# A change to a kernel

A Trainium2 kernel in raw Bass. Each change is traced through the code before it is run; then its result is given, and at the end why.

## The inputs

From the reference program:

~~~python
D_MODEL = 1024
BATCH = 1
SEQ = 256
DEPTH = 2
GRID_W = 64
CTX_LEN = 256
HEAD_DIM = 64
A_HEADS = 8
A_KV_HEADS = 2
A_GROUP = A_HEADS // A_KV_HEADS
B_HEADS = 4
C_GROUPS = 4
C_GROUP_DIM = 64
C_WIDTH = C_GROUPS * C_GROUP_DIM
POOL_WINDOWS = (2, 4, 8, 16)
NA_WIN_ROWS = 8
NA_WIN_COLS = 16
Q_BLOCK = 128
ROPE_THETA = 10000.0
AXIS_ROPE_DIM = HEAD_DIM // 2
N_BRANCHES = 3
D_FF = 2816
N_EXPERTS = 8
TOP_K = 2
D_FF_EXPERT = 3584
N_DENSE_LAYERS = (DEPTH + 1) // 2
N_MOE_LAYERS = DEPTH // 2
EPS = 1e-6
A_Q = A_HEADS * HEAD_DIM
A_KV = A_KV_HEADS * HEAD_DIM
B_W = B_HEADS * HEAD_DIM
IN_SPLITS = (A_Q, A_KV, A_KV, B_W, B_W, B_W, C_WIDTH, N_BRANCHES * D_MODEL)
IN_COLS = sum(IN_SPLITS)
kernel_name = "hybrid_parallel_gqa_natten_pool_moe_diffusion"
_drawn_inputs = setup_inputs
def setup_inputs(seed: int = 0) -> dict:
    key = jax.random.key(seed)
    ks = jax.random.split(key, 32)
    f32 = jnp.float32
    D = D_MODEL
    def nrm(k, shape, scale):
        return jax.random.normal(k, shape, f32) * scale
    return {
        "x": nrm(ks[0], (BATCH, SEQ, D), 1.0),
        "c": nrm(ks[1], (BATCH, D), 1.0),
        "ctx": nrm(ks[2], (BATCH, CTX_LEN, D), 1.0),
        "c_ctx": nrm(ks[3], (D,), 1.0),
        "w_mod": nrm(ks[4], (DEPTH, D, 6 * D), 0.5 * D ** -0.5),
        "b_mod": nrm(ks[5], (DEPTH, 6 * D), 0.02),
        "norm1_g": 1.0 + nrm(ks[6], (DEPTH, D), 0.02),
        "norm2_g": 1.0 + nrm(ks[7], (DEPTH, D), 0.02),
        "w_in": nrm(ks[8], (DEPTH, D, IN_COLS), D ** -0.5),
        "q_norm_g": 1.0 + nrm(ks[9], (DEPTH, HEAD_DIM), 0.02),
        "k_norm_g": 1.0 + nrm(ks[10], (DEPTH, HEAD_DIM), 0.02),
        "na_rel_bias": nrm(ks[11], (DEPTH, B_HEADS, 2 * NA_WIN_ROWS - 1, 2 * NA_WIN_COLS - 1), 0.5),
        "pool_w": nrm(ks[12], (DEPTH, C_GROUPS, C_GROUP_DIM, C_GROUP_DIM), C_GROUP_DIM ** -0.5),
        "pool_scale": 1.0 + nrm(ks[13], (DEPTH, C_WIDTH), 0.1),
        "w_branch_a": nrm(ks[14], (DEPTH, A_Q, D), A_Q ** -0.5),
        "w_branch_b": nrm(ks[15], (DEPTH, B_W, D), B_W ** -0.5),
        "w_branch_c": nrm(ks[16], (DEPTH, C_WIDTH, D), C_WIDTH ** -0.5),
        "w_out": nrm(ks[17], (DEPTH, D, D), D ** -0.5),
        "ffn_w1": nrm(ks[18], (N_DENSE_LAYERS, D, D_FF), D ** -0.5),
        "ffn_w3": nrm(ks[19], (N_DENSE_LAYERS, D, D_FF), D ** -0.5),
        "ffn_w2": nrm(ks[20], (N_DENSE_LAYERS, D_FF, D), D_FF ** -0.5),
        "router_w": nrm(ks[21], (N_MOE_LAYERS, D, N_EXPERTS), D ** -0.5),
        "router_b": nrm(ks[22], (N_MOE_LAYERS, N_EXPERTS), 0.01),
        "moe_w1": nrm(ks[23], (N_MOE_LAYERS, N_EXPERTS, D, D_FF_EXPERT), D ** -0.5),
        "moe_w3": nrm(ks[24], (N_MOE_LAYERS, N_EXPERTS, D, D_FF_EXPERT), D ** -0.5),
        "moe_w2": nrm(ks[25], (N_MOE_LAYERS, N_EXPERTS, D_FF_EXPERT, D), D_FF_EXPERT ** -0.5),
        "final_g": 1.0 + nrm(ks[26], (D,), 0.02),
    }
def setup_inputs(seed=0):
    import zlib
    import numpy as np
    out = dict(_drawn_inputs(seed))
    spreads = {}
    factors = {'norm1_g': 7.039,
     'norm2_g': 3.814,
     'q_norm_g': 8.0,
     'k_norm_g': 8.0,
     'na_rel_bias': 5.724,
     'router_b': 4.63,
     'final_g': 2.79}
    for name, (base, spread) in spreads.items():
        noise = np.random.default_rng([zlib.crc32(name.encode()), seed]).standard_normal(out[name].shape)
        drawn = base * np.exp(spread * noise) if base else spread * noise
        out[name] = __import__('jax').numpy.asarray(drawn.astype(out[name].dtype))
    for name, factor in factors.items():
        out[name] = (out[name] * factor).astype(out[name].dtype)
    return out
~~~

## The kernel

This version passes the check below. Parts that the changes do not touch are left out, as marked.

~~~python
from contextlib import ExitStack
import numpy as np
import concourse.bass as bass
from concourse import mybir
F32 = mybir.dt.float32
F32R = mybir.dt.float32r
I32 = mybir.dt.int32
ALU = mybir.AluOpType
ACT = mybir.ActivationFunctionType
AX = mybir.AxisListType.X
P = 128
D = 1024
DC = D // P
S = 256
T = 2 * S
CTX, LAT = 0, 1
DEPTH = 2
HD = 64
GRID_W = 64
# ... lines 20 to 26 left out
SLOTS = 96
PASSES = -(-S // SLOTS)
EPS = 1e-6
SLAB = 2048
RING = 3
MOE_RING = 14
BANKS = 5
# ... lines 34 to 44 stand in the diff
    for _l in range(DEPTH):
        VEC_COLS[_name, _l] = (_at, _at + _n)
        _at += _n
for _name, _n in (("final", DC), ("cond", 2 * DC), ("rw", DC * N_EXPERTS), ("rb", N_EXPERTS)):
    VEC_COLS[_name] = (_at, _at + _n)
    _at += _n
N_VEC = _at
W_IN_Q = (0, 1)
# ... lines 53 to 58 stand in the diff
def attention_steps(layer):
    return [(p, t) for p, (_, _, stream) in enumerate(attention_pairs(layer))
# ... lines 61 to 85 left out
def schedule():
    slabs, fills = [], []
    def mod(i):
        if i not in MOD_AT_START and i not in OUT_OF_RING:
            slabs.extend([("mod", 2 * i), ("mod", 2 * i + 1)])
        if i % 2 == 0:
            fills.append(("mod", i // 2))
    def turned_mod(g):
        fills.append(("turned_mod", g))
    def norm(key):
        fills.append(("stat", key))
    def last_blocks(key):
        for s in (CTX, LAT):
            for i, name in enumerate(LAST_BLOCKS[key]):
                fills.append(name + (s,))
                if (s, i) == (LAT, 0):
# ... lines 102 to 117 stand in the diff
            fills.append(("stat", (1, 1), LAT))
            fills.append(("in", 1, ("av", 0)))
            fills.extend(("in", 1, ("bk", m, LAT)) for m in range(2))
            fills.append(("in", 1, ("av", 1)))
        fills.extend(("in", layer, n) for n in names)
# ... lines 123 to 189 left out
SLABS, FILLS = schedule()
SPLITS = {k: n for n, k in enumerate(k for k in SLABS if is_split(k))}
OWN_PLACE = {("w1", 0, 0): 2, ("in", 1, W_IN_BK): 3, ("w3", 0, 0): 4, ("in", 1, W_IN_KV): 4}
IN_TURN = [k for k in SPLITS if k not in OWN_PLACE]
SPLIT_PLACE = {**{k: n % 2 for n, k in enumerate(IN_TURN)}, **OWN_PLACE}
def place_before(key):
    if key in OWN_PLACE or IN_TURN.index(key) < 2:
        return None
    return IN_TURN[IN_TURN.index(key) - 2]
SHARED = [("in", 0, 0), ("in", 0, 1), ("out", 0, 3), ("w2", 2, 3)]
SHARED += [("in", 1, s) for s in (1, W_IN_BQ, W_IN_BV, W_IN_U, *range(W_IN_GATE, 19))]
SHARED += [(kind, 1, j) for kind in ("proj", "out") for j in range(4)]
SHARED.sort(key=SPLITS.get)
def last_fill(slab):
    kind = slab[0]
    if kind == "in":
        _, layer, s = slab
# ... lines 207 to 215 left out
    elif kind in ("w1", "w3"):
# ... lines 217 to 232 left out
for _n in range(STEPS):
# ... lines 234 to 243 left out
def build(nc, a):
    with ExitStack() as ctx:
# ... lines 246 to 248 left out
        def sem(name):
            return ctx.enter_context(nc.semaphore(name))
        def psum(name, shape):
            return ctx.enter_context(nc.psum_tensor(name, shape, F32))
        ring = [at(f"slab{i}", 8 * i, [P, DC, 256]) for i in range(RING)]
# ... lines 254 to 260 stand in the diff
        Y_HI = at("Y_HI", 168, [P, DC, T], F32R)
        BK = at("BK", 72, [P, 2, T])
# ... lines 263 to 275 left out
        XT = at("XT", 116, [P, DC, T])
# ... lines 277 to 285 left out
        SQ_SUM, SQ = ({k: at(f"{n}{k[0]}{k[1]}", kb_ if k in ((0, 2), (1, 1)) else kb, [P, T])
# ... lines 287 to 296 left out
        CONST = at("CONST", 189, [P, N_CONST])
        VEC = at("VEC", 195, [P, N_VEC])
        kb = 195 + N_VEC * 4 / 1024
        small = {}
# ... lines 301 to 344 left out
        ident, ones, eps = const("ident"), const("ones"), const("eps")
        MOD = [small["mod0"], small["mod1"]]
        def mod_vec(layer, part, chunk, stream):
            col = (part * DC + chunk) * 2 + (1 - stream)
            return MOD[layer][:, col:col + 1]
        bank = [psum(f"bank{i}", [P, 512]) for i in range(BANKS)]
        turned_pair = psum("turned_pair", [P, 1024])
        turned = [turned_pair[:, 512 * i:512 * i + 512] for i in range(2)]
        pv_bank = psum("pv_bank", [P, 512])
# ... lines 354 to 359 stand in the diff
        side_in = [sem(f"side_in{i}") for i in range(2)]
        bcast_ready = {k: sem(f"bcast_ready{i}") for i, k in enumerate(((0, 1), (0, 2), (1, 1)))}
        hi_ready, lo_pool, lo_dve = sem("hi_ready"), sem("lo_pool"), sem("lo_dve")
# ... lines 363 to 375 left out
        sq_ready = {k: sem(f"sq_ready{i}") for i, k in enumerate(norms)}
        sq_summed = {k: sem(f"sq_summed{i}") for i, k in enumerate(norms)}
        stat_ready, final_rms, final_rrms = sem("stat_ready"), sem("final_rms"), sem("final_rrms")
        rrms_ready = {k: sem(f"rrms_ready{i}") for i, k in enumerate(norms)}
        tmp_ready = {k: sem(f"tmp_ready{i}") for i, k in enumerate(norms[0:3])}
# ... lines 381 to 383 left out
        h_lo_dve = {k: sem(f"h_lo_dve{i}") for i, k in enumerate(norms[0:3])}
        scale_ready = sem("scale_ready")
# ... lines 386 to 389 left out
        bias_in, bias_ready = [sem(f"bias_in{l}") for l in L], sem("bias_ready")
# ... lines 391 to 421 left out
        def wait_taken(eng, key):
            n = FILLS[key]
            eng.wait_ge(free[n % BANKS], n // BANKS + 1)
        def wait_mod(eng, i):
            if i % 2:
                wait_full(eng, ("mod", i // 2))
# ... lines 428 to 431 left out
        def wait_parts(eng, key):
            eng.wait_ge(lo_pool, SPLITS[key] + 1)
            if key in SHARED:
                eng.wait_ge(lo_dve, SHARED.index(key) + 1)
        def low_part(eng, engine, key, lo_col, hi_col, done):
            n, at = SPLITS[key], SLABS[key]
            eng.wait_ge(hi_ready, n + 1)
            eng.wait_ge(slab_in[at % RING], 16 * (at // RING + 1))
            raw, hi, lo = (t[:].rearrange("p k n -> p (k n)")[:, lo_col:hi_col]
# ... lines 441 to 448 stand in the diff
        LOW_BY_DVE = (0, 4)
        LOW_BY_POOL = (1, 2, 3, 5, 6, 7)
        def wait_first_h_low(eng, c):
            if c in LOW_BY_DVE:
                eng.wait_ge(h_lo_dve[0, 1], LOW_BY_DVE.index(c) + 1)
            else:
                eng.wait_ge(h_lo_ready, LOW_BY_POOL.index(c) + 1)
# ... lines 456 to 461 left out
        def root_col(layer, j, g, stream):
            tiles, first = (4, 2 * stream) if layer == 0 else (2, 0)
# ... lines 464 to 502 left out
        def _(sp):
            def slab_source(key):
# ... lines 505 to 513 left out
                _, part, i = key
# ... lines 515 to 517 left out
            def load_slab(n, key):
                if n >= RING:
                    before = order[n - RING]
                    if is_split(before):
                        wait_parts(sp, before)
                    else:
                        wait_mod(sp, before[1] // 2)
                dst = ring[n % RING].rearrange("p k n -> p (k n)")[:, 0:slab_size(key)]
# ... lines 526 to 533 stand in the diff
                    wait_full(sp, ("in", 0, ("u", 1)))
                else:
                    wait_mod(sp, OUT_OF_RING[n - 2])
                for m in range(2):
                    sp.dma_start(side_slab[2 * (n % 2) + m][:].rearrange("p k n -> p (k n)"), a["w_mod"][2 * i + m])\
# ... lines 539 to 541 left out
            def row_loads(n):
                if n == 4:
                    wait_full(sp, ("w3", 0, 0, 1, LAT))
                    sp.dma_start(COND_ROW[:].rearrange("p a n -> p (a n)"), a["cond_row"]).then_inc(cond_row_in, 16)
                for _ in range(ROW_LOADS.get(n, 0)):
                    r = next(row_at)
                    if r >= 3:
                        sp.wait_ge(rows_made, row_sums(r - 2))
                    sp.dma_start(row_slab[r % 3][:].rearrange("p a n -> p (a n)"), a["w_mod_rows"][r])\
                        .then_inc(row_in[r % 3], 16)
# ... lines 552 to 563 stand in the diff
                    sp.dma_start(BIAS[:].rearrange("p a h n -> p (a h n)"), a["rel_bias"][1]).then_inc(bias_in[1], 16)
                load_slab(n, order[n])
                if n >= ffn_at:
                    row_loads(n - ffn_at)
                if order[n][0] == "mod" and order[n][1] % 2 == 0:
# ... lines 569 to 585 left out
            def expert_rest(e, i):
                for k in range(MOE_RING, N_EXPERT_SLABS):
                    wait_slab_used(sp, k - MOE_RING, i)
# ... lines 589 to 594 left out
            wait_taken(sp, ("proj", 1, 3, 2, 1))
            for k in range(5):
                stream_load(k)
            for k in range(RING):
                wait_parts(sp, ("out", 1, 4 - RING + k))
                stream_load(5 + k)
            wait_full(sp, ("out", 1, 3, 1))
            for k in range(5 + RING, MOE_RING):
                stream_load(k)
            for k in range(MOE_RING, len(STREAM)):
                sp.wait_ge(slab_used, k - MOE_RING + 1)
# ... lines 606 to 609 left out
            def final(again):
                for c in (0, 6, 2, 4):
                    if c in LAST_CHUNKS:
                        sp.wait_ge(out_pool, 2 * again + 2)
                    else:
                        sp.wait_ge(out_ready, 6 * again + c + 2)
                    sp.dma_start(a["out"][:, S * c:S * (c + 2)], OUT[:, c:c + 2, :].rearrange("p k n -> p (k n)"))\
                        .then_inc(out_done, 16)
                if again:
                    sp.wait_ge(out_done, 16 * DC)
            most = most_tokens(sp)
            final(0)
            overflow_steps(sp, most, overflow, lambda: [sp.sem_inc(s, 16 * ROUNDS) for s in moe_in], final)
            sp.wait_ge(out_done, 16 * DC // 2)
        @block.gpsimd
        def _(pool):
# ... lines 626 to 634 stand in the diff
            def small_loads(layer):
                pool.dma_start(PW[:].rearrange("p a n -> p (a n)"), a["pool_w"][layer]).then_inc(pw_in, 16)
# ... lines 637 to 644 stand in the diff
                next_low_part()
            wait_full(pool, ("poolw", 0, 1))
            small_loads(1)
            for _ in range(W_IN_GATE + 2, W_IN_GATE + 20):
# ... lines 649 to 667 left out
            def final(again):
                pool.wait_ge(final_rrms, again + 1)
                for n, c in enumerate(LAST_CHUNKS):
                    pool.wait_ge(final_rms, 3 * again + n + 2)
                    nc.gpsimd.tensor_tensor(OUT[:, c, :], OUT[:, c, :], RINVF[:], ALU.mult).then_inc(out_pool, 1)
# ... lines 673 to 676 left out
        def _(pe):
            def fill(key):
                n = FILLS[key]
                if n >= BANKS:
                    pe.wait_ge(free[n % BANKS], n // BANKS)
                return bank[n % BANKS]
            def filled(ins, key):
                ins.then_inc(full[FILLS[key] % BANKS], 1)
            def slab(key):
                if is_split(key):
                    wait_parts(pe, key)
                    return w_hi[SPLIT_PLACE[key]], w_lo[SPLIT_PLACE[key]]
                n = SLABS[key]
                pe.wait_ge(slab_in[n % RING], 16 * (n // RING + 1))
                return (ring[n % RING],)
            mm = nc.tensor.matmul
# ... lines 693 to 710 left out
            def mod(i):
                key, second = ("mod", i // 2), i % 2
                out = acc(key) if second else fill(key)
                if i in MOD_AT_START:
                    w = start_slab[2 * i:2 * i + 2]
                    pe.wait_ge(start_in[i], 32)
                elif i in OUT_OF_RING:
                    n = OUT_OF_RING.index(i)
                    w = side_slab[2 * (n % 2):2 * (n % 2) + 2]
                    pe.wait_ge(side_in[n % 2], 32 * (n // 2 + 1))
                else:
                    w = [slab(("mod", 2 * i + n))[0] for n in range(2)]
                for k in range(DC):
                    at = 34 * k + 2 - 2 * second
                    for n in range(2):
                        q = 2 * n + k % 2
                        ins = mm(out[32 * q:32 * q + 32, 0:256], small["cond"][:, at:at + 32], w[n][:, k, :],
                                 start=k < 2 and not second, stop=k >= DC - 2 and second == 1)
                if second:
                    filled(ins, key)
                else:
# ... lines 732 to 739 stand in the diff
                    ins = mm(out[:, 8 * m:8 * m + 8], small["modrow"][:, row:row + P], const("fold"),
                             start=True, stop=True)
                filled(ins, ("turned_mod", g))
# ... lines 743 to 761 stand in the diff
                    ins = mm(out[:, P * t:P * t + P], small["rrms"][:, t:t + 1].to_broadcast([P, P]), ident,
                             start=True, stop=True)
                ins.then_inc(bcast_ready[key], 1)
            def stream_stat(key, s):
                out = fill(("stat", key, s))
                pe.wait_ge(sq_summed[key], DC - 1 + 4 * s)
# ... lines 768 to 790 left out
            def first_block(key, s, w, names):
                outs = [fill(name) for name in names]
# ... lines 793 to 841 left out
            def first_in_proj():
# ... lines 843 to 852 left out
                def by_token(name, w, tiles, c0, c1):
                    out = fill(("in", layer, name))
                    for n, t in enumerate(tiles):
                        ins = split_chain(out[:, n * (c1 - c0):(n + 1) * (c1 - c0)],
# ... lines 857 to 871 stand in the diff
                w = slab(("in", layer, W_IN_KV))
                for m in range(2):
                    by_token(("av", m), w, (2 * m, 2 * m + 1), 0, 256)
                w = slab(("in", layer, W_IN_BQ))
# ... lines 876 to 888 left out
                w = slab(("in", layer, W_IN_U))
                for m in range(2):
                    by_token(("u", m), w, (2 * m, 2 * m + 1), 0, 256)
# ... lines 892 to 897 stand in the diff
                             start=True, stop=True)
                filled(ins, ("qkstat", layer))
            def q_turn(layer):
                lo, hi = x_range(layer)
                out = fill(("qkturn", layer))
# ... lines 903 to 926 left out
            def attention(layer):
                pairs, steps = attention_pairs(layer), attention_steps(layer)
                c_lat = lat_col(layer)
                def scores(n):
# ... lines 931 to 934 left out
                    q, keys, _ = place(branch, j)
# ... lines 936 to 941 left out
                    outs = [fill(("score", layer, n, g)) for g in range(2)]
# ... lines 943 to 969 left out
                def values(p, n):
# ... lines 971 to 978 left out
                    tiles = 4 if stream == LAT else 2
# ... lines 980 to 1043 left out
            def out_proj(layer):
# ... lines 1045 to 1049 left out
                outs = [fill(("out", layer, 0, m)) for m in range(2)]
# ... lines 1051 to 1069 left out
            def feed_forward():
                done = 0
                for part, n in enumerate(PART_CHUNKS):
# ... lines 1073 to 1101 left out
                    outs = [fill(("down", part, 0, m)) for m in range(2)]
# ... lines 1103 to 1306 left out
                    scatter_quarter(n, gath[n % 2])
                pe.wait_ge(x_added, i * 4 + 4)
# ... lines 1309 to 1320 stand in the diff
                else:
                    first_in_proj()
# ... lines 1323 to 1351 left out
        def _(act):
            af = nc.scalar.activation
            hi_of = iter(SPLITS)
            def high_part():
                key = next(hi_of)
                act.wait_ge(slab_in[SLABS[key] % RING], 16 * (SLABS[key] // RING + 1))
                if place_before(key):
                    wait_full(act, last_fill(place_before(key)))
                elif key == ("w1", 0, 0):
                    for b in range(3):
                        for m in range(2):
                            wait_taken(act, ("proj", 0, 3, b, m))
                elif key == ("w3", 0, 0):
                    for b in range(3):
                        for m in range(2):
                            wait_full(act, ("proj", 0, 3, b, m))
                elif key in (("in", 1, W_IN_BK), ("in", 1, W_IN_KV)):
                    act.wait_ge(rows_made, row_sums(len(ROW_SLABS)))
                raw, hi = (t[:].rearrange("p k n -> p (k n)")[:, 0:slab_size(key)]
                           for t in (ring[SLABS[key] % RING], w_hi[SPLIT_PLACE[key]]))
                af(hi, raw, ACT.Copy).then_inc(hi_ready, 1)
            def squares(key, lo, hi, chunks, src_ready):
                if chunks[0] == 0 and key != (0, 1):
                    af(small["sqrt"][:], eps, ACT.Sqrt)
                for c in chunks:
# ... lines 1377 to 1383 stand in the diff
                    .then_inc(freed(("stat", key)), 1)
# ... lines 1385 to 1395 stand in the diff
                    af(H_FIRST[:, c % 4, S:T], TMP[:, c % 2, S:T], ACT.Identity, scale=scale[:, 2 * c:2 * c + 1],
                       bias=mod_vec(0, 0, c, LAT)).then_inc(h_ready, 1)
# ... lines 1398 to 1402 left out
            def norm_by_stream(key, after, names, between):
                layer, w = key
                part = 0 if w == 1 else 3
                def square(c, s):
                    i = LAST_BLOCKS[key].index(names[c])
                    wait_taken(act, LAST_BLOCKS[key][i] + (s,))
                    act.wait_ge(sq_summed[key], c - 2 + 4 * s)
                    af(sq_bank[c % 2][:, 0:S], XT[:, c, stream_cols(s)], ACT.Square).then_inc(sq_ready[key], 1)
# ... lines 1411 to 1470 left out
            def query_roots(layer):
# ... lines 1472 to 1474 left out
                af(small["qks"][:, 0:8 * tq].rearrange("p (j t c) -> p j t c", j=4, c=2), sums, ACT.Sqrt,
                   scale=1.0 / HD, bias=eps).then_inc(freed(("qkturn", layer)), 1)
# ... lines 1477 to 1524 left out
            def attention(layer):
                pairs, steps = attention_pairs(layer), attention_steps(layer)
                def exps(n):
# ... lines 1528 to 1532 left out
                    for g in range(2):
                        key = ("score", layer, n, g)
                        for qt in (t,) if stream == LAT else range(2):
# ... lines 1536 to 1538 left out
                            scale = small["qkr"][:, root:root + 1] if branch == "A" else 1.0
# ... lines 1540 to 1555 left out
                def result(p):
                    branch, j, stream = pairs[p]
                    chunk = j if branch == "A" else 4 + j
# ... lines 1559 to 1621 left out
            def feed_forward():
                before = None
                q = 0
                for part, n in enumerate(PART_CHUNKS):
                    for s in range(n // 2):
# ... lines 1627 to 1634 left out
                        before = ("w3", part, s)
# ... lines 1636 to 1650 left out
            def gathered_out(made, j, place, experts, src):
                act.wait_ge(gathered, made)
                rows = src[:, 0:2 * experts * SLOTS].rearrange("p (c e n) -> p c e n", c=2, e=experts)
                for c in range(2):
                    k = 2 * j + c
                    ins = af(HE[:, place:place + experts, k, :], rows[:, c], ACT.Identity,
                             scale=small["scale2"][:, 2 * k:2 * k + 1], bias=mod_vec(1, 3, k, LAT))
# ... lines 1658 to 1761 left out
            act.wait_ge(scale_ready, 4)
# ... lines 1763 to 1768 left out
            def final(again):
                for c in range(DC):
                    act.wait_ge(x_added, 4 * N_EXPERTS * PASSES if again else 4 * (N_EXPERTS - 1) + c // 2 + 1)
                    af(SQF[:, c, :], XT[:, c, S:T], ACT.Square).then_inc(sqf_ready, 1)
                lo = VEC_COLS["final"][0]
                act.wait_ge(stat_ready, again + 1)
                af(RMSF[:], up[0][:, 0:S], ACT.Sqrt, scale=1.0 / D, bias=eps).then_inc(final_rms, 1)
                for c in LAST_CHUNKS:
                    af(OUT[:, c, :], XT[:, c, S:T], ACT.Copy, scale=VEC[:, lo + c:lo + c + 1]).then_inc(final_rms, 1)
# ... lines 1778 to 1782 left out
        def _(dve):
# ... lines 1784 to 1789 left out
            def mod(i):
                if i % 2 == 0:
                    return
                key, row = ("mod", i // 2), 256 * (i // 2 % 2)
                wait_full(dve, key)
                v.tensor_copy(small["modrow"][:, row:row + 256], acc(key)[:, 0:256]).then_inc(freed(key), 1)
            def turned_mod(g):
# ... lines 1797 to 1811 stand in the diff
                    wait_taken(dve, ("turned_mod", 6 * layer + part))
                else:
                    dve.wait_ge(row_parts_made, 2 if w == 1 else 3)
                streams = 1 if (layer, w) == (1, 2) else 2
                lo = VEC_COLS[f"g{w}", layer][0]
                g = VEC[:, lo:lo + DC].unsqueeze(2).to_broadcast([P, DC, streams])
                v.scalar_tensor_tensor(
                    small[f"scale{w}"][:].rearrange("p (a b) -> p a b", b=2)[:, :, 0:streams],
                    MOD[layer][:, 16 * part:16 * part + 16].rearrange("p (a b) -> p a b", b=2)[:, :, 0:streams],
                    1.0, g, ALU.add, ALU.mult).then_inc(scale_ready, 1)
            def row_rrms(key, tiles):
                wait_taken(dve, ("stat", key))
                v.reciprocal(small["rrms"][:, 0:tiles], small["rms"][:, 0:tiles]).then_inc(rrms_ready[key], 1)
            def router():
                g = VEC[:, VEC_COLS["rw"][0]:VEC_COLS["rw"][1]].rearrange("p (k e) -> p k e", k=DC)
                scales = small["scale2"][:].rearrange("p (k s) -> p k s", s=2)[:, :, 0:1]
                dve.wait_ge(scale_ready, 4)
# ... lines 1829 to 1832 left out
            def router_bias():
                key = ("router_bias",)
                wait_full(dve, key)
                v.tensor_tensor(small["router_bias"][:], acc(key)[:, 0:N_EXPERTS], vec("rb"), ALU.add)\
                    .then_inc(freed(key), 1)
# ... lines 1838 to 1843 stand in the diff
                    if c >= 2:
                        dve.wait_ge(h_ready, c - 1)
                        dve.wait_ge(h_ctx_ready, c - 1)
                    v.tensor_tensor(TMP[:, c % 2, :], XT[:, c, :], turned[0][:], ALU.mult).then_inc(tmp_ready[key], 1)
                def h_ctx(c):
# ... lines 1849 to 1851 left out
                    scale = small["scale1"]
                    v.tensor_scalar(H_FIRST[:, c % 4, 0:S], TMP[:, c % 2, 0:S], scale[:, 2 * c + 1:2 * c + 2],
                                    mod_vec(0, 0, c, CTX), ALU.mult, ALU.add)\
                        .then_inc(h_ctx_ready, 1)
                def h_low(c):
# ... lines 1857 to 1875 stand in the diff
                n = hi - lo
                if c > 1:
                    dve.wait_ge(sq_summed[key], c - 1)
                total = SQ_SUM[key][:, 0:n]
                v.tensor_tensor(total, SQ[key][:, 0:n] if c == 1 else total, sq_bank[c % 2][:, 0:n], ALU.add)\
                    .then_inc(sq_summed[key], 1)
# ... lines 1882 to 1894 left out
            def half_sum(key, c, s):
                dve.wait_ge(sq_ready[key], 4 * s + c + 1)
                dve.wait_ge(sq_summed[key], 4 * s + c - 1)
                total = SQ_SUM[key][:, stream_cols(s)]
                v.tensor_tensor(total, total, sq_bank[c % 2][:, 0:S], ALU.add).then_inc(sq_summed[key], 1)
            def residuals_by_stream(part, names, key, shared):
# ... lines 1901 to 1906 left out
                def scaled(c, s):
                    wait_taken(dve, names[c] if c < 4 else names[c] + (s,))
                    dve.wait_ge(bcast_ready[key], s + 1)
                    if c >= 4:
                        wait_h_low(dve, key, c - 4, s)
                    v.scalar_tensor_tensor(H_NEW[:, c % 4, stream_cols(s)], XT[:, c, stream_cols(s)],
                                           scales[:, 2 * c + 1 - s:2 * c + 2 - s], bcast_bank[s][:, 0:S],
                                           ALU.mult, ALU.mult).then_inc(tmp_ready[key], 1)
# ... lines 1915 to 1988 left out
            def low_half(key):
# ... lines 1990 to 1996 stand in the diff
                        .then_inc(bias_ready, 1)
            def qk_norm(layer):
                lo, hi = x_range(layer)
                cols = 8 * (4 if layer == 0 else 2)
                q_lo = VEC_COLS["gq", layer][0]
# ... lines 2002 to 2004 left out
                for j in range(4):
                    dve.wait_ge(qk_sq[layer], j + 1)
                    q = QK[:, j, 0:hi - lo]
                    v.tensor_scalar(q, q, small["gq8"][:, 0:1], None, ALU.mult).then_inc(q_gained[layer], 1)
# ... lines 2009 to 2028 left out
            def k_norm(layer):
                for m in range(2):
                    dve.wait_ge(k_sq, 2 * layer + m + 1)
                    v.tensor_reduce(small["k_sums"][:, 4 * m:4 * m + 4],
                                    K_TOK_SQ[:, 2 * m:2 * m + 2, :].rearrange("p t (g n) -> p (t g) n", g=2), AX,
                                    ALU.add).then_inc(k_summed, 1)
# ... lines 2035 to 2046 left out
                link(v.tensor_tensor(x, x, const("cos"), ALU.mult))
# ... lines 2048 to 2160 left out
            def mod_rows(n):
                for _ in range(n):
# ... lines 2163 to 2183 left out
                    if (group, i) in ((5, 3), (7, 3), (11, 3)):
                        dve.wait_ge(rows_made, row_sums(r + 1))
                        first = {5: 5, 7: 0, 11: 2}[group]
                        chunks = DC * (part + 1 - first)
# ... lines 2188 to 2233 left out
                    ins = v.scalar_tensor_tensor(lg[:, t, :], acc(("fold",))[:, N_EXPERTS * t:N_EXPERTS * t + N_EXPERTS],
                                                 small["rrms"][:, t:t + 1], small["router_bias"][:], ALU.mult, ALU.add)
# ... lines 2236 to 2282 left out
            def onehot(experts, again=0):
                iota = const("iota")[:, SLOTS * again:SLOTS * (again + 1)]
# ... lines 2285 to 2288 left out
            def weighted(e, again=0):
                iota = const("iota")[:, SLOTS * again:SLOTS * (again + 1)]
# ... lines 2291 to 2369 left out
            def expert(e, i, again):
# ... lines 2371 to 2378 left out
                token_low_parts(i)
                for n in range(4):
# ... lines 2381 to 2391 stand in the diff
                else:
                    first_norm()
# ... lines 2394 to 2415 left out
            def final(again):
# ... lines 2417 to 2420 left out
                for c in range(LAST_CHUNKS[0]):
                    v.scalar_tensor_tensor(OUT[:, c, :], XT[:, c, S:T], VEC[:, lo + c:lo + c + 1], RINVF[:],
                                           ALU.mult, ALU.mult).then_inc(out_ready, 1)
            final(0)
            overflow_steps(dve, most, expert, skip, final)
def constants():
    c = np.zeros((P, N_CONST), np.float32)
    def put(name, value):
        lo, hi = CONST_COLS[name]
# ... lines 2430 to 2434 left out
    perm = np.zeros((P, P))
    perm[partner, p] = 1.0
# ... lines 2437 to 2491 left out
    for part, n in enumerate(PART_CHUNKS):
# ... lines 2493 to 2502 left out
        lo, hi = VEC_COLS[name]
# ... lines 2504 to 2541 left out
~~~

## The check

Each version is built for the chip and then run in the instruction-level simulator with its race detector on. The run must end, and the outputs must be finite and agree with the reference within bounds. A version can fail by a data race, a semaphore race, a deadlock, NaN or inf, wrong values, a read of memory that it has not written, or a refusal by the build. The simulator fills memory that was never written with NaN and refuses most reads of bytes that still belong to an earlier tile.

## Change 1, to the kernel above

~~~diff
--- before.py
+++ after.py
@@ -34,11 +34,12 @@
 MASKED = -1e30
 CONST_COLS = {}
 _at = 0
-for _name, _n in (("ident", P), ("ones", P), ("perm", P), ("before", P), ("blk2", 32), ("cos", S), ("sin", S),
-                  ("wmask", GRID_W), ("iota", PASSES * SLOTS), ("lower", 64), ("eps", 1), ("fold", 8), ("pick", 8)):
+for _name, _n in (("ident", P), ("ones", P), ("eps", 1), ("fold", 8), ("perm", P), ("before", P), ("blk2", 32), ("cos", S),
+                  ("sin", S), ("wmask", GRID_W), ("iota", PASSES * SLOTS), ("lower", 64), ("pick", 8)):
     CONST_COLS[_name] = (_at, _at + _n)
     _at += _n
 N_CONST = _at
+N_FIRST_CONST = CONST_COLS["perm"][0]
 VEC_COLS = {}
 _at = 0
 for _name, _n in (("bmod", 48), ("g1", DC), ("g2", DC), ("gq", 1), ("gk", 1), ("pscale", 2)):
@@ -53,6 +54,7 @@
 W_IN_KV, W_IN_BQ, W_IN_BK, W_IN_BV, W_IN_U, W_IN_GATE = 2, 3, 4, 5, 6, 7
 MOD_PAIRS = 24
 MOD_AT_START = range(4)
+START_PAIRS = (0, 2, 1, 3)
 def attention_pairs(layer):
     streams = (LAT, CTX) if layer == 0 else (LAT,)
     return [(b, j, s) for b, n in (("A", 4), ("B", 2)) for j in range(n) for s in streams]
@@ -102,16 +104,17 @@
                     fills.append(("stat", key, CTX))
     mod(0)
     mod(1)
+    norm((0, 1))
     turned_mod(0)
-    norm((0, 1))
     mod(2)
     mod(3)
-    turned_mod(1)
     for layer in range(DEPTH):
         for s in IN_ORDER[layer]:
             slabs.append(("in", layer, s))
         names = [("q", j) for j in range(4)]
         if layer == 0:
+            fills.extend(("in", 0, names.pop(0)) for _ in range(2))
+            turned_mod(1)
             names += [("av", m) for m in range(2)]
         else:
             fills.extend(("in", 1, ("bk", m, CTX)) for m in range(2))
@@ -254,7 +257,7 @@
         w_hi = [at(f"w_hi{i}", kb, [P, DC, 256], F32R) for i, kb in enumerate((24, 32, 64, 148, 168))]
         w_lo = [at(f"w_lo{i}", kb, [P, DC, 256], F32R) for i, kb in enumerate((40, 48, 56, 156, 176))]
         start_slab = [at(f"start_slab{i}", kb, [P, DC, 256]) for i, kb in
-                      enumerate((56, 64, 72, 80, 88, 100, 148, 156))]
+                      enumerate((56, 64, 72, 80, 88, 108, 148, 156))]
         side_slab = [at(f"side_slab{i}", 24 + 8 * i, [P, DC, 256]) for i in range(4)]
         Y = at("Y", 56, [P, DC, T])
         Y_LO = at("Y_LO", 56, [P, DC, T], F32R)
@@ -354,6 +357,7 @@
         sq_bank = [turned[1], pv_bank]
         bcast_bank = [turned[0], pv_bank]
         consts_in, vecs_in, x_in = sem("consts_in"), sem("vecs_in"), sem("x_in")
+        rest_of_consts_in, scale_half = sem("rest_of_consts_in"), sem("scale_half")
         pool_in = [sem(f"pool_in{l}") for l in range(DEPTH)]
         slab_in = [sem(f"slab_in{i}") for i in range(RING)]
         start_in = [sem(f"start_in{i}") for i in MOD_AT_START]
@@ -441,8 +445,6 @@
                            for t in (ring[at % RING], w_hi[SPLIT_PLACE[key]], w_lo[SPLIT_PLACE[key]]))
             engine.tensor_tensor(lo, raw, hi.bitcast(F32), ALU.subtract).then_inc(done, 1)
         def dve_cols(key):
-            if key == ("in", 0, 1):
-                return 15 * SLAB // 16
             return slab_size(key) // 2 if key in SHARED else 0
         def slab_size(key):
             return PART_CHUNKS[key[1]] * 256 if key[0] == "w2" else SLAB
@@ -526,8 +528,9 @@
                 sp.dma_start(dst, slab_source(key)).then_inc(slab_in[n % RING], 16)
             order = list(SLABS)
             def start_mod(i):
-                for n in (2 * i, 2 * i + 1):
-                    sp.dma_start(start_slab[n][:].rearrange("p k n -> p (k n)"), a["w_mod"][n]).then_inc(start_in[i], 16)
+                for m in range(2):
+                    sp.dma_start(start_slab[2 * i + m][:].rearrange("p k n -> p (k n)"),
+                                 a["w_mod"][2 * START_PAIRS[i] + m]).then_inc(start_in[i], 16)
             def side_load(i):
                 n = OUT_OF_RING.index(i)
                 if n < 2:
@@ -552,12 +555,15 @@
             sp.dma_start(VEC[:], a["vecs"]).then_inc(vecs_in, 16)
             start_mod(0)
             sp.dma_start(XT[:].rearrange("p k n -> p (k n)"), a["xt"]).then_inc(x_in, 16)
-            sp.dma_start(CONST[:], a["consts"]).then_inc(consts_in, 16)
+            sp.dma_start(CONST[:, 0:N_FIRST_CONST], a["consts"][:, 0:N_FIRST_CONST]).then_inc(consts_in, 16)
             start_mod(1)
+            load_slab(0, order[0])
             start_mod(2)
-            load_slab(0, order[0])
             start_mod(3)
             for n in range(1, len(order)):
+                if n == RING:
+                    sp.dma_start(CONST[:, N_FIRST_CONST:N_CONST], a["consts"][:, N_FIRST_CONST:N_CONST])\
+                        .then_inc(rest_of_consts_in, 16)
                 if order[n] == ("in", 1, W_IN_BV):
                     wait_full(sp, last_fill(("in", 1, W_IN_BK)))
                     sp.dma_start(POOL[:].rearrange("p a g n -> p (a g n)"), a["pool_mat"]).then_inc(pool_in[1], 16)
@@ -626,9 +632,12 @@
             lo_of = iter(SPLITS)
             def next_low_part():
                 key = next(lo_of)
-                low_part(pool, nc.gpsimd, key, dve_cols(key), slab_size(key), lo_pool)
-            def h_low_parts():
-                for c in LOW_BY_POOL:
+                if key == ("in", 0, 0):
+                    low_part(pool, nc.gpsimd, key, 0, slab_size(key) - dve_cols(key), lo_pool)
+                else:
+                    low_part(pool, nc.gpsimd, key, dve_cols(key), slab_size(key), lo_pool)
+            def h_low_parts(chunks):
+                for c in chunks:
                     pool.wait_ge(h_hi_ready[0, 1], c + 1)
                     nc.gpsimd.tensor_tensor(H_LO[:, c, :], H_FIRST[:, c % 4, :], H_HI[:, c, :].bitcast(F32),
                                             ALU.subtract).then_inc(h_lo_ready, 1)
@@ -637,8 +646,9 @@
                 if layer == 0:
                     pool.dma_start(BIAS[:].rearrange("p a h n -> p (a h n)"), a["rel_bias"][0]).then_inc(bias_in[0], 16)
             next_low_part()
-            h_low_parts()
+            h_low_parts(LOW_BY_POOL[0:3])
             next_low_part()
+            h_low_parts(LOW_BY_POOL[3:])
             pool.dma_start(POOL[:].rearrange("p a g n -> p (a g n)"), a["pool_mat"]).then_inc(pool_in[0], 16)
             small_loads(0)
             for _ in range(2, W_IN_GATE + 2):
@@ -732,8 +742,6 @@
                     ins.then_inc(first_pair_made, 1)
             def turned_mod(g):
                 out = fill(("turned_mod", g))
-                if g == 0:
-                    pe.wait_ge(consts_in, 16)
                 wait_taken(pe, ("mod", g))
                 for m in range(2):
                     row = 256 * (g % 2) + P * m
@@ -743,19 +751,16 @@
             def beside(out, n, cols=512):
                 for _ in range(n):
                     mm(out[:, 0:cols], ident, CONST[:, 0:cols], start=True, stop=True)
-            BESIDE = 4
             BESIDE_GATHER = 2
             def first_norm():
                 key, tiles = (0, 1), T // P
                 out = fill(("stat", key))
-                pe.wait_ge(sq_summed[key], DC - 2)
+                pe.wait_ge(consts_in, 16)
+                pe.wait_ge(sq_summed[key], DC - 1)
                 for t in range(tiles):
-                    mm(out[:, t:t + 1], SQ_SUM[key][:, P * t:P * t + P], ones[:, 0:1], start=t == 0, stop=False)
-                pe.wait_ge(sq_ready[key], DC)
-                for t in range(tiles):
-                    ins = mm(out[:, t:t + 1], SQ[key][:, P * t:P * t + P], ones[:, 0:1], start=False,
-                             stop=t == tiles - 1)
+                    ins = mm(out[:, t:t + 1], SQ_SUM[key][:, P * t:P * t + P], ones[:, 0:1], start=True, stop=True)
                 filled(ins, ("stat", key))
+                turned_mod(0)
                 out = turned[0]
                 pe.wait_ge(rrms_ready[key], 1)
                 for t in range(tiles):
@@ -857,15 +862,25 @@
                                           [(piece(h, ALL, k, slice(P * t, P * t + P)),
                                             piece(w, ALL, k, slice(c0, c1))) for k in range(DC)])
                     filled(ins, ("in", layer, name))
-                w = slab(("in", 0, 0))
-                outs = [(("q", m), w, m, fill(("in", 0, ("q", m)))) for m in range(2)]
+                key = ("in", 0, 0)
+                w = w_hi[SPLIT_PLACE[key]], w_lo[SPLIT_PLACE[key]]
+                mod(2)
+                outs = [(("q", m), m, fill(("in", 0, ("q", m)))) for m in range(2)]
                 for k in range(DC):
                     wait_first_h_low(pe, k)
-                    for name, w, m, out in outs:
+                    if k == 0:
+                        pe.wait_ge(lo_pool, SPLITS[key] + 1)
+                    if k == DC // 2:
+                        pe.wait_ge(lo_dve, SHARED.index(key) + 1)
+                    for name, m, out in outs:
                         ins = products(out[:, 0:hi - lo], piece(w, ALL, k, slice(P * m, P * m + P)),
                                        piece(h, ALL, k, slice(lo, hi)), k == 0, k == DC - 1)
                         if k == DC - 1:
                             filled(ins, ("in", layer, name))
+                    if k == 0:
+                        mod(3)
+                    if k == 1:
+                        turned_mod(1)
                 w = slab(("in", 0, 1))
                 for m in range(2):
                     by_feature(("q", 2 + m), w, m, lo, hi)
@@ -892,6 +907,8 @@
             def qk_stat(layer):
                 lo, hi = x_range(layer)
                 out = fill(("qkstat", layer))
+                if layer == 0:
+                    pe.wait_ge(rest_of_consts_in, 16)
                 pe.wait_ge(qk_sq[layer], 4)
                 for j in range(4):
                     ins = mm(out[32 * j:32 * j + 32, 0:hi - lo], const("blk2"), QK_SQ[:, j, 0:hi - lo],
@@ -1309,12 +1326,7 @@
             pe.wait_ge(cond_ready, 1)
             mod(0)
             mod(1)
-            turned_mod(0)
             first_norm()
-            mod(2)
-            mod(3)
-            turned_mod(1)
-            beside(pv_bank, BESIDE)
             for layer in L:
                 if layer:
                     second_in_proj()
@@ -1377,7 +1389,7 @@
                     src_ready(c)
                     if c >= 2:
                         act.wait_ge(sq_summed[key], max(1, c - 2))
-                    af((sq_bank[c % 2] if 0 < c < DC - 1 else SQ[key])[:, 0:hi - lo], XT[:, c, lo:hi], ACT.Square).then_inc(sq_ready[key], 1)
+                    af((sq_bank[c % 2] if 0 < c < DC - (key != (0, 1)) else SQ[key])[:, 0:hi - lo], XT[:, c, lo:hi], ACT.Square).then_inc(sq_ready[key], 1)
             def row_roots(key, tiles):
                 wait_full(act, ("stat", key))
                 af(small["rms"][:, 0:tiles], acc(("stat", key))[:, 0:tiles], ACT.Sqrt, scale=1.0 / D, bias=eps)\
@@ -1385,11 +1397,13 @@
             def first_norm():
                 key = (0, 1)
                 af(small["sqrt"][:], eps, ACT.Sqrt)
+                high_part()
                 row_roots(key, T // P)
-                high_part()
                 scale = small["scale1"]
-                act.wait_ge(scale_ready, 1)
+                act.wait_ge(scale_half, 1)
                 for c in range(DC):
+                    if c == DC // 2:
+                        act.wait_ge(scale_ready, 1)
                     act.wait_ge(tmp_ready[key], c + 1)
                     if c >= 4:
                         wait_first_h_low(act, c - 4)
@@ -1797,15 +1811,24 @@
                 key = ("turned_mod", g)
                 wait_full(dve, key)
                 layer, part = divmod(g, 6)
-                lo = VEC_COLS["bmod", layer][0] + 8 * part
                 for q in range(2):
+                    chunk = DC * q + 4 * part if g < 2 else DC * part + 4 * q
+                    lo = VEC_COLS["bmod", layer][0] + chunk
                     src = acc(key)[:, 0:16].rearrange("p (m a s r) -> p a s m r", m=2, a=2, s=2)[:, q]
-                    b = VEC[:, lo + 4 * q:lo + 4 * q + 4].rearrange("p (s m) -> p s m", s=2).unsqueeze(3)\
-                        .to_broadcast([P, 2, 2, 2])
-                    c = 16 * part + 8 * q
+                    b = VEC[:, lo:lo + 4].rearrange("p (s m) -> p s m", s=2).unsqueeze(3).to_broadcast([P, 2, 2, 2])
+                    c = 2 * chunk
                     ins = v.tensor_tensor(MOD[layer][:, c:c + 8].rearrange("p (s m r) -> p s m r", s=2, m=2),
                                           src, b, ALU.add)
                 ins.then_inc(freed(key), 1)
+            def first_scale(g):
+                wait_taken(dve, ("turned_mod", g))
+                lo = VEC_COLS["g1", 0][0] + 4 * g
+                gain = VEC[:, lo:lo + 4].unsqueeze(2).to_broadcast([P, 4, 2])
+                v.scalar_tensor_tensor(
+                    small["scale1"][:, 8 * g:8 * g + 8].rearrange("p (a b) -> p a b", b=2),
+                    MOD[0][:, 16 + 8 * g:16 + 8 * g + 8].rearrange("p (a b) -> p a b", b=2),
+                    1.0, gain, ALU.add, ALU.mult).then_inc(scale_ready if g else scale_half, 1)
+                dve.wait_ge(scale_ready if g else scale_half, 1)
             def scale(layer, w):
                 part = 1 if w == 1 else 4
                 if 6 * layer + part < MOD_GROUPS:
@@ -1838,6 +1861,8 @@
             def first_norm():
                 key, layer, w = (0, 1), 0, 1
                 row_rrms(key, T // P)
+                turned_mod(0)
+                first_scale(0)
                 mod(2)
                 dve.wait_ge(bcast_ready[key], 1)
                 def scaled(c):
@@ -1857,19 +1882,22 @@
                     dve.wait_ge(h_hi_ready[key], c + 1)
                     v.tensor_tensor(H_LO[:, c, :], H_FIRST[:, c % 4, :], H_HI[:, c, :].bitcast(F32),
                                     ALU.subtract).then_inc(h_lo_dve[key], 1)
+                first, n = ("in", 0, 0), slab_size(("in", 0, 0))
                 scaled(0)
-                scaled(1)
-                low_part(dve, v, ("in", 0, 0), 0, dve_cols(("in", 0, 0)), lo_dve)
-                mod(3)
-                turned_mod(1)
-                scale(0, 1)
-                dve.wait_ge(scale_ready, 1)
                 for c in range(DC):
                     h_ctx(c)
-                    if c + 1 < DC and c:
+                    if c < 4:
                         scaled(c + 1)
+                    elif c + 2 < DC:
+                        scaled(c + 2)
                     if c in LOW_BY_DVE:
                         h_low(c)
+                    if c == 3:
+                        scaled(5)
+                        low_part(dve, v, first, n - dve_cols(first), n, lo_dve)
+                        mod(3)
+                        turned_mod(1)
+                        first_scale(1)
                 low_part(dve, v, ("in", 0, 1), 0, dve_cols(("in", 0, 1)), lo_dve)
             def sum_squares(key, lo, hi, c):
                 dve.wait_ge(sq_ready[key], c + 1)
@@ -1990,7 +2018,7 @@
                 low_part(dve, v, key, 0, dve_cols(key), lo_dve)
             def bias(layer):
                 dve.wait_ge(bias_in[layer], 16)
-                dve.wait_ge(consts_in, 16)
+                dve.wait_ge(rest_of_consts_in, 16)
                 for qt in range(2):
                     view = BIAS[:, qt, :, :].rearrange("p h (r c) -> p (h r) c", c=GRID_W)
                     v.tensor_tensor(view, view, const("wmask").unsqueeze(1).to_broadcast([P, 16, GRID_W]), ALU.add)\
@@ -2381,11 +2409,10 @@
                     add_quarter(n, 4 * i + n + 1, gath[n % 2])
             v.memset(small["cond"][:], 0.0).then_inc(cond_zeroed, 1)
             dve.wait_ge(vecs_in, 16)
-            for c in range(1, DC - 1):
+            for c in range(1, DC):
                 sum_squares((0, 1), 0, T, c)
             mod(0)
             mod(1)
-            turned_mod(0)
             for layer in L:
                 if layer:
                     second_in_proj()
~~~

### Trace

1. The hunks in order.
- CONST_COLS is reordered: ident, ones, eps, fold lead, and N_FIRST_CONST = 128+128+1+8 = 265.
- START_PAIRS = (0, 2, 1, 3).
- Fills become mod 0, stat, turned_mod 0, mod 1, q0, q1, turned_mod 1, q2 and so on.
- start_slab5 moves from 100 to 108 KiB.
- Two new semaphores, `rest_of_consts_in` and `scale_half`.
- dve_cols of ("in",0,1) becomes 1024.
- SP loads pairs by START_PAIRS and splits the CONST load; slab 0 is loaded earlier.
- Pool takes the first half of ("in",0,0) and does h_low 1,2,3, then the second slab, then 5,6,7.
- PE: the stat is summed whole by DVE, turned_mod(0) sits inside first_norm, and mod(2), mod(3), turned_mod(1) sit inside the first projection; `beside` goes; qk_stat waits for the rest.
- ACT: square 7 goes to a bank, high_part precedes row_roots, and the scale wait is split.
- DVE: turned_mod indexing, first_scale, reordered first_norm, the bias wait, sums up to chunk 7.

2. Constants. First-part readers are `ident`, `ones`, `eps`, `fold`, all in columns 0..264. PE waits `consts_in` 16 in first_norm ahead of turned_mod(0), so the wait removed from turned_mod is replaced. `beside` reads `CONST[:, 0:512]`, past 265; its early call is removed and BESIDE_GATHER belongs to the later gather. The second DMA is issued at n = 3, before load_slab(3) blocks, and writes disjoint columns. blk2 is guarded by `pe.wait_ge(rest_of_consts_in, 16)`, wmask by the DVE wait. Does any early reader of perm, cos or pick precede these? DVE rope lines are left out; the shown qk_norm chain follows PE's qkstat. Nothing printed reads them earlier.

3. Pair swap. i = 1 loads w_mod 4,5 (pair 2: scale, chunks 0-3); i = 2 loads 2,3 (pair 1: shift, chunks 4-7). Group 0 holds pairs 0,2, and group 1 holds 1,3. In turned_mod for g = 0: q = 0 gives chunk 0, q = 1 chunk 8, columns 0 and 16. For g = 1: chunks 4 and 12, columns 8 and 24. mod_vec places part 1 chunk 4 at (8+4)*2 = 24, which agrees. For g = 2, 16+4q doubles to the old 16*part+8q. bmod uses the same chunk. first_scale(0) reads MOD 16..23 with gains 0..3, first_scale(1) 24..31 with gains 4..7. The indexing is consistent.

4. Squares. ACT chunk 7 now writes pv_bank (7%2 = 1) after sq_summed >= 5, meaning the sum of chunk 5 has left that bank. Chunk 6 waits 4, chunk 2 waits 1. DVE's sums reach 7 and PE waits DC-1 = 7. Only chunk 0 uses SQ, read at c = 1. Four stat matmuls each with start=True share a bank: the Trainium skill's PSUM page states that first_mm clears bits, not data, so finished columns remain. No accumulation is open among them.

5. Fill banks: mod0→0, stat→1, tm0→2, mod1→3, q0→4, q1→0, tm1→1, q2→2. PE calls fill in just that order. q1 needs free[0] >= 1 (DVE mod(1)); tm1 needs free[1] >= 1 (ACT row_roots). During the interleaving, open groups mod1, q0, q1 sit in banks 3, 4, 0, and tm1 in bank 1. Thus no start=True clears another group's bits.

6. Does the interleaving deadlock? PE at k = 0 needs h_low(0) by DVE and lo_pool >= 1. Pool needs hi_ready 1; ACT's high_part needs only slab 0's load, which SP issues unconditionally. DVE at c = 0,1,2,3 runs h_ctx(c), scaled(c+1); at c = 3 scaled(5) requires h_ready and h_ctx_ready >= 4. ACT chunks 0-3 need scale_half and tmp_ready, and h_ctx(3) has just been issued. Then DVE mod(3) waits for PE's mod(3), which follows k = 0; PE turned_mod(1) after k = 1 waits for DVE's copy. DVE then takes turned_mod(1) and issues first_scale(1). ACT's chunk 4 resumes. PE k = 4 waits lo_dve >= 1, issued before DVE's mod(3). The circle is open.

7. TMP slots. scaled(5) overwrites slot 1 after h(3) on both engines. At c = 4, h_ctx(4) precedes scaled(6), which waits for 5; at c = 5 scaled(7) waits for 6. Chunks remain in order 0..7, so `tmp_ready` counts hold.

8. Can Pool block? After chunks 1,2,3 it waits hi_ready >= 2 before 5,6,7. ACT's wait_first_h_low reaches only chunk 3, and DVE's h_low(4) depends on h_hi alone, so ACT can finish all eight chunks. ACT's second high_part is in left-out lines; if it came after draining q0, PE would need h_low 5 and a cycle would exist. The printed lines do not show that.

9. Split of slab 0. SHARED holds ("in",0,0) at index 0 and ("in",0,1) at 1. Flattened columns 0..1023 are k = 0..3 by Pool, 1024..2047 k = 4..7 by DVE. PE waits lo_pool before k = 0, lo_dve 1 at k = 4. Each part waits hi_ready, so w_hi is ordered too. wait_parts on SP covers both readers before slot 0 is reloaded.

10. Start slabs read later. mod(2) and mod(3) now run while H_FIRST, TMP, H_HI, H_LO are being written. Slabs 4,5 are 88..96 and 108..116, slabs 6,7 are 148..164. XT begins at 116, so 108..116 just fits. Addresses of H_FIRST, TMP and SQ are left out; the move away from 100..108 suits an H buffer there, and no printed buffer collides. Pool's POOL and BIAS loads come after h_low 7, which depends on scale_ready and so on mod(3).

11. MOD and scale1 hazards. ACT for c < 4 reads MOD 0..7 and scale1 0..7 after scale_half, which follows turned_mod(0). DVE then writes 8..15 and 24..31, scale1 8..15: disjoint. first_scale waits turned_mod's completion and its own semaphore, so DVE's read-after-write is guarded. scale_ready still rises once in first_norm, keeping later thresholds.

12. Forecast. No printed line gives a fault. The riskiest new accesses are the late mod(3) read of start slabs beside H writes, and Pool's earlier wait for hi_ready 2. The second is closed as far as shown by ACT's waits reaching only chunk 3; the first rests on left-out addresses. A pass is likeliest, with a race the chief alternative.

Verdict before the run: it passes the check (chance of passing: 77 in 100).

### Result

The version passed the check. It also gave the right result on a Trainium2 chip.

## Why change 1 passed

A near version failed with a data race:

~~~text
RaceCondition: Single-core race (core 0)
READ(CONST_119) without proper synchronization with prior op WRITE(CONST_119) that updates rest_of_consts_in to 16, but this READ only waited on rest_of_consts_in >= 0. The prior op is SDMA packets on HWDGE queue of SP (qSPDynamicHW) engines 0,1,2,3,4,5,6,7,8,9,10,11,12,13,14,15 (#14 on engine 0).
Prior Instruction I-208 :  SP DMACopy out=[dt.float32@CONST_119_set+265:[[1489, 128], [1, 1224]]] in=[dt.float32@in_consts_set+265:[[1489, 128], [1, 1224]]] queue=qSPDynamicHW mode=Copy oob_is_err=True cce_op=AluOpType.bypass single_packet=False ant_dge_precooked=True  update:S[rest_of_consts_in]+=16
[cut]
~~~

From that version to this one:

~~~diff
--- before.py
+++ after.py
@@ -2019,5 +2019,5 @@
             def bias(layer):
                 dve.wait_ge(bias_in[layer], 16)
-                dve.wait_ge(consts_in, 16)
+                dve.wait_ge(rest_of_consts_in, 16)
                 for qt in range(2):
                     view = BIAS[:, qt, :, :].rearrange("p h (r c) -> p (h r) c", c=GRID_W)
~~~

The change splits one load of CONST into two, and the place most easily broken is a reader left on the old semaphore. `consts_in` now counts only `CONST[:, 0:N_FIRST_CONST]`, 265 columns. The other 1224 of 1489 arrive in a second DMA under `rest_of_consts_in`. In `bias`, DVE reads `const("wmask")`, which the new order puts at columns 1065 to 1128, inside the second part. The line that keeps it right is `dve.wait_ge(rest_of_consts_in, 16)`.

The near version kept `dve.wait_ge(consts_in, 16)` there, and that is the only differing line. Its message names the SP write at offset 265, 1224 columns wide, and a READ that waited only on `rest_of_consts_in >= 0`. The reading instruction is cut off, so the `wmask` read is the likely partner, by the differing line.

The rule comes from the message, and the Trainium skill's DMA page agrees: a DMA's data has landed once its own semaphore has the full increment, and here the earlier load's `consts_in` does not show it for the second load. Before the change, one DMA filled all of CONST, so `consts_in` covered `wmask` too. The near version on a chip: not run.

PE has its own wait, `pe.wait_ge(rest_of_consts_in, 16)`, before `const("blk2")`.

The trace in hindsight. The forecast was right. Step 2 decided it: it put `wmask` behind "the DVE wait", the line the near version lacks. Step 12 nevertheless ranked other accesses as riskiest. Two other statements of step 2 do not hold on the printed code: one rope line is printed, `link(v.tensor_tensor(x, x, const("cos"), ALU.mult))`, and the shown `qk_norm` lines wait on `qk_sq`, which PE's `qk_stat` itself waits on, so nothing printed puts them after qkstat.

Step 10 is false in "no printed buffer collides": by address `start_slab` 6 and 7, at 148 and 156, coincide with `w_hi[3]` and `w_lo[3]`. Place 3 is used by ("in", 1, W_IN_BK), whose high part first waits for `rows_made`, so the overlap is apart in time.

Steps 2, 8 and 10 rested on left-out lines: the waits before the rope reads, ACT's second high part, the addresses of the H buffers. The result settles that no deadlock or race there showed in the simulator run, and that the chip run gave the right result.

To carry over. When one load is split in two with a semaphore each, list every reader of the columns that moved to the second part and check that it waits on the second semaphore, on its own engine or through an ordered chain.
